# A change to a kernel

A Trainium2 kernel in raw Bass for eight cores. Each change is traced through the code before it is run; then its result is given, and at the end why.

## The inputs

From the reference program:

~~~python
D_MODEL = 1024
BATCH = 1
SEQ = 512
DEPTH = 1
HEAD_DIM = 64
ROPE_THETA = 10000.0
EPS = 1e-6
SWA_Q_HEADS = 8
SWA_KV_HEADS = 2
SWA_WINDOW = 128
SWA_BLOCK = 128
MOBA_HEADS = 8
MOBA_BLOCK = 256
MOBA_TOPK = 3
MOBA_Q_CHUNK = 16
GLA_HEADS = 4
GLA_DK = 64
GLA_DV = 128
GLA_GATE_RANK = 16
GLA_TAU = 16.0
GLA_CHUNK = 64
N_BRANCH = 3
SWA_WIDTH = SWA_Q_HEADS * HEAD_DIM
MOBA_WIDTH = MOBA_HEADS * HEAD_DIM
GLA_WIDTH = GLA_HEADS * GLA_DV
D_FF = -(-8 * D_MODEL // (3 * 256)) * 256
IN_SIZES = (
    SWA_Q_HEADS * HEAD_DIM, SWA_KV_HEADS * HEAD_DIM, SWA_KV_HEADS * HEAD_DIM,
    MOBA_HEADS * HEAD_DIM, MOBA_HEADS * HEAD_DIM, MOBA_HEADS * HEAD_DIM,
    GLA_HEADS * GLA_DK, GLA_HEADS * GLA_DK, GLA_HEADS * GLA_DV,
    GLA_GATE_RANK, GLA_HEADS * GLA_DV,
    N_BRANCH * D_MODEL,
)
D_IN = sum(IN_SIZES)
kernel_name = "hybrid_swa_moba_gla_block"
_drawn_inputs = setup_inputs
def setup_inputs(seed: int = 0) -> dict:
    key = jax.random.key(seed)
    ks = jax.random.split(key, 24)
    f32 = jnp.float32
    nrm = lambda k, shape, scale: jax.random.normal(k, shape, f32) * scale
    gain = lambda k, shape: 1.0 + 0.05 * jax.random.normal(k, shape, f32)
    return {
        "x": nrm(ks[0], (BATCH, SEQ, D_MODEL), 1.0),
        "positions": jnp.broadcast_to(jnp.arange(SEQ, dtype=jnp.int32), (BATCH, SEQ)),
        "attn_norm": gain(ks[1], (DEPTH, D_MODEL)),
        "w_in": nrm(ks[2], (DEPTH, D_MODEL, D_IN), D_MODEL ** -0.5),
        "swa_q_norm": gain(ks[3], (DEPTH, HEAD_DIM)),
        "swa_k_norm": gain(ks[4], (DEPTH, HEAD_DIM)),
        "swa_sinks": nrm(ks[5], (DEPTH, SWA_Q_HEADS), 0.5),
        "moba_q_norm": gain(ks[6], (DEPTH, HEAD_DIM)),
        "moba_k_norm": gain(ks[7], (DEPTH, HEAD_DIM)),
        "gla_w_alpha": nrm(ks[8], (DEPTH, GLA_GATE_RANK, GLA_HEADS * GLA_DK), GLA_GATE_RANK ** -0.5),
        "gla_b_alpha": nrm(ks[9], (DEPTH, GLA_HEADS * GLA_DK), 0.1),
        "gla_out_norm": gain(ks[10], (DEPTH, GLA_DV)),
        "w_branch_swa": nrm(ks[11], (DEPTH, SWA_WIDTH, D_MODEL), SWA_WIDTH ** -0.5),
        "w_branch_moba": nrm(ks[12], (DEPTH, MOBA_WIDTH, D_MODEL), MOBA_WIDTH ** -0.5),
        "w_branch_gla": nrm(ks[13], (DEPTH, GLA_WIDTH, D_MODEL), GLA_WIDTH ** -0.5),
        "w_out": nrm(ks[14], (DEPTH, D_MODEL, D_MODEL), D_MODEL ** -0.5),
        "ffn_norm": gain(ks[15], (DEPTH, D_MODEL)),
        "w_ffn_gate": nrm(ks[16], (DEPTH, D_MODEL, D_FF), D_MODEL ** -0.5),
        "w_ffn_up": nrm(ks[17], (DEPTH, D_MODEL, D_FF), D_MODEL ** -0.5),
        "w_ffn_down": nrm(ks[18], (DEPTH, D_FF, D_MODEL), D_FF ** -0.5),
    }
def setup_inputs(seed=0):
    import zlib
    import numpy as np
    out = dict(_drawn_inputs(seed))
    spreads = {}
    factors = {'swa_q_norm': 8.0,
     'swa_k_norm': 8.0,
     'swa_sinks': 200.0,
     'moba_q_norm': 8.0,
     'moba_k_norm': 8.0,
     'gla_b_alpha': 3.664,
     'gla_out_norm': 2.91}
    for name, (base, spread) in spreads.items():
        noise = np.random.default_rng([zlib.crc32(name.encode()), seed]).standard_normal(out[name].shape)
        drawn = base * np.exp(spread * noise) if base else spread * noise
        out[name] = __import__('jax').numpy.asarray(drawn.astype(out[name].dtype))
    for name, factor in factors.items():
        out[name] = (out[name] * factor).astype(out[name].dtype)
    return out
~~~

## The kernel

This version passes the check below. Parts that the changes do not touch are left out, as marked.

~~~python
from contextlib import ExitStack
import numpy as np
import concourse.bass as bass
from concourse import mybir
F32 = mybir.dt.float32
F32R = mybir.dt.float32r
BF16 = mybir.dt.bfloat16
I32 = mybir.dt.int32
ALU = mybir.AluOpType
ACT = mybir.ActivationFunctionType
AX_X = mybir.AxisListType.X
NCORES = 8
P = 128
D = 1024
S = 512
OWN = S // NCORES
T = S // P
K = D // P
HD = 64
HEADS = 8
KV = 2
PAIRS = HEADS // 2
GH, GDK, GDV = 4, 64, 128
GK = GH * GDK
RANK = 16
F = 2816
FH = F // 2
FK = F // P
WIN = 2 * P
EPS = 1e-6
NEG = -1e30
PAST = S - OWN
C_QA, C_KA, C_VA, C_QB, C_KB, C_VB = 0, 512, 640, 768, 1280, 1792
C_QG, C_KG, C_VG, C_LOW, C_R, C_GATE = 2304, 2560, 2816, 3328, 3344, 3856
KGA_W = GK + RANK
PANELS = [("kga", K, KGA_W, 4, (1, 1, 1, 1, 2, 2)), ("kb", K, 512, 4, 4), ("q", K, 1024, 0, 2), ("gate0", K, 1024, 0, 2),
# ... lines 37 to 40 left out
FW = [512, 512, FH - 1024]
# ... lines 42 to 44 left out
CHUNK = 8192
SLOTS = 13
SCRATCH = 256
MORE_SLOTS = [("rope", ("gate1", 2)), ("keys_T", ("gate1", 4)), ("linear_values", ("gate2", 4)), ("decays", ("gate2", 4)),
              ("first_rests", ("vb", 0)), ("first_rows", ("vb", 0)), ("last_rests", ("vb", K - 1)),
              ("last_rows", ("vb", K - 1)), ("probabilities", ("br2", 2))]
MORE_SLOT = {}
ALL_SLOTS = SLOTS
# ... lines 53 to 55 left out
def pieces(kt, per):
    sizes = per if isinstance(per, tuple) else [min(per, kt - k) for k in range(0, kt, per)]
    first = [sum(sizes[:n]) for n in range(len(sizes))]
    return list(zip(first, sizes))
CHUNKS = []
AT = {}
STEP = {}
DONE = {}
CHUNK_STEP = []
_n = _off = 0
for _name, _kt, _w, _blocks, _per in PANELS:
    _starts = dict(pieces(_kt, _per))
    for _k in range(_kt):
        if _k in _starts:
# ... lines 70 to 72 left out
            _off += P * _cols
        AT[_name, _k] = (len(CHUNKS) - 1, (_k - _first) * _w)
        if _k == _kt - 1 and _blocks:
            for _t in range(_blocks):
                _n += 1
# ... lines 78 to 82 left out
STREAM = _off
KV_STEPS = [(name, k, w) for name, kt, w, blocks, _ in PANELS if blocks for k in range(kt)]
KV_AT = {(name, k): n for n, (name, k, w) in enumerate(KV_STEPS)}
HI_RING = 4
PLACE = []
AT_ONCE = -1
# ... lines 89 to 91 left out
for _i in range(len(CHUNKS)):
    if not _free:
        _free.append((PLACE[_freed][0], _freed))
        _free += [(MORE_SLOT[name], _freed) for name, past in MORE_SLOTS if AT[past][0] == _freed]
        _freed += 1
    _s, _dep = _free.pop(0)
    _uses[_s] += 1
    PLACE.append((_s, _uses[_s], _dep))
HEAD = 16
X_PIECES = [(0, 1), (1, 2), (2, 3), (3, 4), (4, 6), (6, 8)]
X_PIECE = {k: n for n, (a, b) in enumerate(X_PIECES) for k in range(a, b)}
WARM_UP = 8
COLS = [slice(0, 256), slice(256, 512)]
HALVES_ORDER = [0, 1, 4, 5, 2, 3, 6, 7]
SS_Q = T * HEADS
Q_FG, Q_GQ, Q_GKB, Q_GKA, Q_SINK, Q_GLAG, NS = 0, 8, 72, 136, 200, 204, 208
def build_layer(nc, x_head, x_T, x_own, small_in, weights, out):
    ctx = ExitStack()
    with ctx:
        def sem(name):
            return ctx.enter_context(nc.semaphore(name))
        R_RING = 384
        assert nc.sbuf_base <= R_RING, nc.sbuf_base
        R_H = R_RING + SLOTS * CHUNK
        R_WHI = R_H + 2 * K * S * 4
        R_ROPE = R_WHI + HI_RING * 2048
        R_LA = R_ROPE + 8192
        R_KB = R_LA + 8192
        R_VG = R_KB + T * 512 * 4
        R_REST = R_VG + T * 512 * 4
        assert K * S * 2 == CHUNK
        def at(name, shape, dt, offset):
            return nc.alloc_sbuf_tensor_at(name, shape, dt, offset=offset)
        R_VB = R_REST
        R_KGA = R_VB + T * 512 * 4
        R_KT = R_KGA + T * GK * 4
# ... lines 128 to 151 left out
        invf = at("invf", [P, HD // 2], F32, R_LA + 4096 + 2560)
        x_all = at("x_all", [P, HEAD + K * S], F32, R_KB - HEAD * 4)
        xT = x_all[:, HEAD:].rearrange("p (k s) -> p k s", k=K)
        gcol, posi, unseen = x_all[:, 0:K], x_all[:, K:K + T + 1].bitcast(I32), x_all[:, K + T + 1:K + T + 2]
        kb = at("kb", [P, T, HEADS, HD], F32, R_KB)
        vg = at("vg", [P, T, 512], F32, R_VG)
        off = [R_REST]
        def small(name, shape, dt=F32):
            n = 1
            for v in shape[1:]:
                n *= v
            t = at(name, shape, dt, off[0])
            off[0] += -(-n * (2 if dt == BF16 else 4) // 32) * 32
            return t
        vb = small("vb", [P, T, HEADS, HD])
        sq_a = at("sq_a", [P, K // 2, S], F32, R_VB)
        sq_b = at("sq_b", [P, K // 2, S], F32, R_KT)
        la_h = at("la_h", [P, T + 2, GK], F32R, R_VB)
        la_l = at("la_l", [P, T + 2, GK], F32R, R_KT)
        act_f = at("act_f", [P, FH], F32, R_VB)
        th = at("th", [P, 512], F32, R_VB + FH * 4)
        kga = small("kga", [P, T, GK])
        osb = at("osb", [P, 2, GDV], F32, R_KGA)
        osq = at("osq", [P, 2, GDV], F32, R_KGA + 1024)
        ybT = at("ybT", [P, PAIRS, OWN], F32, R_KGA + 1024)
        tg1 = at("tg1", [P, 512], F32, R_KGA + 2048)
        vgo = at("vgo", [OWN, 2, GDV], F32, R_KGA)
        st = at("st", [P, 2, GDV], F32, R_KGA + 1024)
        kT = small("kT", [P, PAIRS, S])
        x_ab = at("x_ab", [P, 512], F32, off[0])
        kva = small("kva", [P, 2, 2 * P])
        R_KAT = off[0]
        kaT = small("kaT", [P, WIN])
        yaT = at("yaT", [P, PAIRS, OWN], F32, R_KAT)
        R_QT = off[0]
        qT = small("qT", [P, PAIRS, P])
        raw_m = at("raw_m", [P, 4, P], F32, R_QT)
        mT = at("mT", [P, K, OWN], F32, R_QT)
        qf = small("qf", [P, 512])
        hO = small("hO", [P, K, OWN])
        qex = small("qex", [P, 2 * GDK])
        qd = small("qd", [P, 2 * GDK])
        decT = small("decT", [P, 4, OWN])
        am = small("am", [P, 2, OWN])
        ctri = small("ctri", [P, OWN])
        R_LOW = off[0]
# ... lines 198 to 201 left out
        R_CTK = off[0]
# ... lines 203 to 213 left out
        mask_w = small("mask_w", [P, WIN], BF16)
        ident = small("ident", [P, P])
        identb = small("identb", [P, P], BF16)
        after_m = small("after_m", [P, P], F32R)
# ... lines 218 to 226 left out
        ry = small("ry", [P, 48])
        ru = small("ru", [P, 48])
        rr = small("rr", [P, 9])
        mx = small("mx", [P, 8])
        den = small("den", [P, 8])
        esk = small("esk", [P, PAIRS])
        tg0 = small("tg0", [P, 512])
        tg = [tg0[:, :], tg1[:, :], tg2[:, :]]
        assert off[0] <= nc.sbuf_top, off[0]
        qn = qf[:, :].rearrange("p (h d) -> p h d", d=HD)
        PS = ctx.enter_context(nc.psum_tensor("PS", [P, 8, 512], F32))
        w_landed = [sem(f"w_landed{s}") for s in range(ALL_SLOTS)]
        xT_landed = [sem(f"xT_landed{n}") for n in range(len(X_PIECES))]
        small_landed = sem("small_landed")
        r_ready, r2_ready = sem("r_ready"), sem("r2_ready")
        own_landed = sem("own_landed")
        out_landed = [sem(f"out_landed{n}") for n in range(2)]
        pe_steps = sem("pe_steps")
        hi_done, lo_done = sem("hi_done"), sem("lo_done")
        act_seq, dve_seq, pool_seq = sem("act_seq"), sem("dve_seq"), sem("pool_seq")
        consts, freqs, ones_set = sem("consts"), sem("freqs"), sem("ones_set")
        x_squared, hT_hi, hT_lo, hO_ready = (sem(n) for n in ("x_squared", "hT_hi", "hT_lo", "hO_ready"))
        sq_added, x_sums = sem("sq_added"), sem("x_sums")
        ang_ready, sin_done, tables_done = sem("ang_ready"), sem("sin_done"), sem("tables_done")
        kga_out, low_T, low_out, z_done, z_read = (sem(n) for n in ("kga_out", "low_T", "low_out", "z_done", "z_read"))
        soft_done, la_ready, la_rounded, la_split = (sem(n) for n in ("soft_done", "la_ready", "la_rounded", "la_split"))
        sums_done, decay_done, qdecay_out = (sem(n) for n in ("sums_done", "decay_done", "qdecay_out"))
        kdec_ready, qdec_ready, dec_T, dec_out = (sem(n) for n in ("kdec_ready", "qdec_ready", "dec_T", "dec_out"))
        kb_out, q_out, kva_out = sem("kb_out"), sem("q_out"), sem("kva_out")
        kb_roped, q_roped, ka_roped = sem("kb_roped"), sem("q_roped"), sem("ka_roped")
        kT_T, kT_out, qT_T, qT_out, kaT_out = (
# ... lines 258 to 275 left out
        BANK = {"q": 0, "gate0": 1, "gate1": 0, "rqg": 4, "gate2": 0, "br0": 4, "br2": 3, "br1": 7, "out": 3,
                "fg0": 4, "fu0": 5, "fg1": 6, "fu1": 7, "fg2": 0, "fu2": 1, "down0": 4, "down1": 5}
        KV_BANK = {"kga": (0, 1, 2, 3), "kb": (4, 5, 6, 7), "kva": (0, 0), "vg": (6, 7, 1, 5), "vb": (6, 7, 1, 5)}
        PM_BANK = (6, 7, 1, 5)
        PMT_BANK = (3, 0, 2, 4)
        PW_BANK = (2, 3)
        T_BANK = (2, 0)
        BANK2 = {"br1": 5, "out": 6}
        def rows_of(i, h):
            half = h if i < 2 else 1 - h
            return slice(half * OWN, (half + 1) * OWN)
        def slot_of(name, k, c0, c1):
            chunk, first = AT[name, k]
            return ring[PLACE[chunk][0]][:, first + c0:first + c1]
        def lo_of(name, k, w):
            chunk, first = AT[name, k]
            return ring_lo[PLACE[chunk][0]][:, first:first + w]
        def landed(engine, name, k):
            chunk, first = AT[name, k]
            if first == 0:
                s, use, _ = PLACE[chunk]
                engine.wait_ge(w_landed[s], 16 * use)
        @block.sync
        def _(sp_):
            def load_xT(n):
                k0, k1 = X_PIECES[n]
                if n == 0:
                    sp_.dma_start(x_all[:, 0:HEAD + S], x_head).then_inc(xT_landed[n], 16)
                else:
                    src = bass.AP(x_T.tensor, (k0 - 1) * P * S, [[(k1 - k0) * S, P], [1, (k1 - k0) * S]])
                    sp_.dma_start(xT[:, k0:k1, :].rearrange("p k s -> p (k s)"), src).then_inc(xT_landed[n], 16)
            load_xT(0)
            for i, (first, cols) in enumerate(CHUNKS):
                s, use, dep = PLACE[i]
                if dep != AT_ONCE:
                    sp_.wait_ge(pe_steps, CHUNK_STEP[dep])
                if dep == AT["vb", 0][0] and PLACE[i - 1][2] != dep:
                    sp_.dma_start(x_ab[:, :], x_own).then_inc(own_landed, 16)
                src = bass.AP(weights.tensor, first, [[cols, P], [1, cols]])
                sp_.dma_start(ring[s][:, 0:cols], src).then_inc(w_landed[s], 16)
                if i + 1 < len(X_PIECES):
                    load_xT(i + 1)
                if i == AT["kb", 0][0]:
                    sp_.dma_start(smalls[:, :], small_in).then_inc(small_landed, 16)
            for n, c in enumerate(COLS):
                sp_.wait_ge(y_final, n + 1)
                sp_.dma_start(out[:, c], x_ab[:, c]).then_inc(out_landed[n], 16)
            for n in range(2):
                sp_.wait_ge(out_landed[n], 16)
        @block.gpsimd
        def _(pool):
            G = nc.gpsimd
            seq = [0]
            def link(ins):
                seq[0] += 1
                ins.then_inc(pool_seq, 1)
                pool.wait_ge(pool_seq, seq[0])
            def keep(tile, op, base, step, mult, fill):
                n = tile.shape[1]
                return G.affine_select(out=tile, in_=tile, compare_op=op, fill=fill, base=base,
                                       pattern=[[step, n]], channel_multiplier=mult)
            link(G.memset(ident[:, :], 0.0))
            G.iota(column[:, :], pattern=[[1, S]], base=0, channel_multiplier=0, allow_small_or_imprecise_dtypes=True)
            keep(ident[:, :], ALU.not_equal, 0, -1, 1, 1.0).then_inc(consts, 1)
            after, own, past = raw_m[:, 0, :], raw_m[:, 1, :], raw_m[:, 3, :]
            G.memset(raw_m[:, 0:3, :], 1.0)
            G.memset(ctri[:, :], 1.0)
# ... lines 343 to 345 left out
            keep(after, ALU.is_gt, 0, -1, 1, 0.0)
            keep(own[:, 0:OWN], ALU.is_gt, 0, -1, 1, 0.0)
            keep(own[:, OWN:P], ALU.is_ge, OWN, 1, -1, 0.0)
            for d in (0, OWN, -OWN):
                link(keep(fold[:, :], ALU.not_equal, d, -1, 1, 1.0))
            link(G.memset(past[0:OWN, :], 1.0))
            link(G.memset(own[OWN:P, 0:OWN], 0.0))
            link(G.memset(own[0:OWN, OWN:P], 0.0))
            for h in range(2):
                link(keep(ctri[h * OWN:(h + 1) * OWN, :], ALU.is_ge, 0, 1, -1, 0.0))
            link(G.tensor_copy(identb[:, :], ident[:, :]))
            for n, m in enumerate((after_m, own_m, ones_r, past_m)):
                G.tensor_copy(m[:, :], raw_m[:, n, :])
            G.tensor_copy(cmask[:, :], ctri[:, :]).then_inc(consts, 1)
            pool.wait_ge(consts, 2)
            pool.wait_ge(xT_landed[0], 16)
            link(G.tensor_scalar(kmask[:, :], column[:, :], unseen, NEG, ALU.is_lt, ALU.mult))
            for h in range(2):
                rows = slice(h * OWN, (h + 1) * OWN)
                link(keep(kmask[rows, PAST:S], ALU.is_ge, 0, -1, 1, NEG))
            link(G.tensor_copy(mask_m[:, :], kmask[:, :]))
            for h in range(2):
                rows = slice(h * OWN, (h + 1) * OWN)
                link(keep(kmask[rows, S - WIN:S], ALU.is_gt, S - WIN - PAST + P, 1, -1, NEG))
            G.tensor_copy(mask_w[:, :], kmask[:, S - WIN:S]).then_inc(consts, 1)
        @block.scalar
        def _(act):
            A = nc.scalar.activation
            seq = [0]
            def link(ins):
                seq[0] += 1
                ins.then_inc(act_seq, 1)
                act.wait_ge(act_seq, seq[0])
            def round_hi(ns):
                for n in ns:
                    name, k, w = KV_STEPS[n]
                    landed(act, name, k)
                    if n >= HI_RING:
                        act.wait_ge(pe_steps, STEP[KV_STEPS[n - HI_RING][:2]])
                    A(whi[n % HI_RING][:, 0:w], slot_of(name, k, 0, w), ACT.Copy).then_inc(hi_done, 1)
            def steps(name):
                return range(KV_AT[name, 0], KV_AT[name, 0] + K)
            act.wait_ge(ones_set, 1)
            A(rr[:, 7:8], ones[:, 0:1], ACT.Copy)
            for k in range(K):
                act.wait_ge(xT_landed[X_PIECE[k]], 16)
                A(hT_h[:, k, :], xT[:, k, :], ACT.Copy, scale=gcol[:, k:k + 1]).then_inc(hT_hi, 1)
                round_hi(steps("kga")[k:k + 1])
            for k in range(K):
                if k % 2 == 0:
                    round_hi(steps("kb")[k // 2:k // 2 + 1])
                sq = sq_a[:, k, :] if k < K // 2 else sq_b[:, k - K // 2, :]
                A(sq, xT[:, k, :], ACT.Square).then_inc(x_squared, 1)
            act.wait_ge(ang_ready, 1)
            A(ang[:, 0:2, :, :], ang[:, 0:2, :, :], ACT.Sin).then_inc(sin_done, 1)
            round_hi(steps("kb")[K // 2:])
            act.wait_ge(r_ready, 1)
            act.wait_ge(hO_ready, 1)
            for t in range(T):
                act.wait_ge(pe_steps, DONE["kb", t])
                A(kb[:, t, :, :], PS[:, KV_BANK["kb"][t], :].rearrange("p (h d) -> p h d", d=HD), ACT.Copy,
                  scale=rr[:, t:t + 1])
                A(kb_sq[:, t, :], PS[:, KV_BANK["kb"][t], :], ACT.Square, scale=rr[:, t:t + 1]).then_inc(kb_out, 1)
            round_hi(steps("kva")[:4])
            act.wait_ge(pe_steps, DONE["q", 0])
            A(qf[:, :], PS[:, 0, :], ACT.Copy, scale=rr[:, 4:5]).then_inc(q_out, 1)
            act.wait_ge(z_read, 1)
            last = A(sp[:, :, :], PS[:, 4:8, 0:GK], ACT.Abs)
            link(last)
            link(A(sp[:, :, :], sp[:, :, :], ACT.Exp, scale=-1.0))
            A(sp[:, :, :], sp[:, :, :], ACT.Ln, bias=1.0).then_inc(soft_done, 1)
            round_hi(steps("kva")[4:])
            act.wait_ge(la_ready, 1)
            A(la_h[:, :, :], la[:, :, :], ACT.Copy).then_inc(la_rounded, 1)
            def gate(b):
                act.wait_ge(pe_steps, DONE[f"gate{b}", 0])
                A(tg[b], PS[:, BANK[f"gate{b}"], :], ACT.Tanh, scale=rr[:, 5:6]).then_inc(gate_out, 1)
            gate(0)
            act.wait_ge(pe_steps, DONE["kva", 1])
            for t in range(2):
                A(kva[:, t, :], PS[:, 0, t * 2 * P:(t + 1) * 2 * P], ACT.Copy,
                  scale=rr[:, T - 2 + t:T - 1 + t]).then_inc(kva_out, 1)
            round_hi(steps("vg")[:4])
# ... lines 429 to 438 left out
            for i in range(PAIRS):
                act.wait_ge(kT_T, i + 1)
                A(kT[:, i, :], PS[:, 2 + i % 2, :], ACT.Copy).then_inc(kT_out, 1)
            act.wait_ge(qT_T, 1)
            A(qT[:, :, :], PS[:, 0, :].rearrange("p (i n) -> p i n", i=PAIRS), ACT.Copy).then_inc(qT_out, 1)
            for t in range(T):
                act.wait_ge(pe_steps, DONE["vg", t])
                A(vg[:, t, :], PS[:, KV_BANK["vg"][t], :], ACT.Copy, scale=rr[:, t:t + 1]).then_inc(vg_out, 1)
            act.wait_ge(kdec_ready, 1)
            act.wait_ge(vg_out, T)
            A(vgo[:, :, :], vg[OWN:P, T - 1, :].rearrange("p (i e v) -> p i e v", e=2, v=GDV)[:, :, 0, :],
              ACT.Copy).then_inc(vgo_out, 1)
            round_hi(steps("vb")[:4])
            for n, i in enumerate((0, 2, 1, 3)):
                act.wait_ge(m_max, n + 1)
# ... lines 454 to 464 left out
            A(pwT[:, 0:2, :, :], PS[:, PW_BANK[0], :].rearrange("p (i t n) -> p i t n", i=2, t=2),
              ACT.Copy).then_inc(pw_out, 1)
            act.wait_ge(y_done, 1)
            A(yaT[:, :, :], PS[:, 4, 0:PAIRS * OWN].rearrange("p (i n) -> p i n", i=PAIRS),
              ACT.Copy).then_inc(y_out, 1)
            act.wait_ge(o_done, 1)
            for t, f in ((osb, ACT.Copy), (osq, ACT.Square)):
# ... lines 472 to 474 left out
            round_hi(steps("vb")[4:6])
# ... lines 476 to 479 left out
            round_hi(steps("vb")[6:])
            for i in (0, 2):
                act.wait_ge(pm_T, i + 1)
                A(pmT[:, i, :, :], PS[:, PMT_BANK[i], :].rearrange("p (t n) -> p t n", t=T), ACT.Copy).then_inc(pm_out, 1)
            for t in range(T):
                act.wait_ge(pe_steps, DONE["vb", t])
                A(vb[:, t, :, :], PS[:, KV_BANK["vb"][t], :].rearrange("p (h d) -> p h d", d=HD), ACT.Copy,
                  scale=rr[:, t:t + 1]).then_inc(vb_out, 1)
            for n in range(2):
                act.wait_ge(m_T, n + 1)
                rows = PS[:, T_BANK[n], 0:4 * OWN].rearrange("p (k h n) -> p k h n", h=2, n=OWN)
                for half in range(2):
                    k = 4 * half + 2 * n
                    A(mT[:, k:k + 2, :], rows[:, :, half, :], ACT.Copy, scale=0.5).then_inc(m_out, 1)
            act.wait_ge(x2_ready, 2)
            A(th[:, :], x_ab[:, :], ACT.Square, accum_out=ss[:, 0:1]).then_inc(x2_sq, 1)
            act.wait_ge(r2_ready, 1)
            for g in range(3):
# ... lines 498 to 502 left out
        def _(dve):
            V = nc.vector
            seq = [0]
            def link(ins):
                seq[0] += 1
                ins.then_inc(dve_seq, 1)
                dve.wait_ge(dve_seq, seq[0])
            FACTOR = 64 / 9
            def mean_square(rows, a, n, scale):
                link(V.tensor_scalar(rv[rows, a:n], ss[rows, a:n], FACTOR * scale, FACTOR * EPS, ALU.mult, ALU.add))
            def rsqrt(rows, a, n):
                v, y, u = rv[rows, a:n], ry[rows, a:n], ru[rows, a:n]
                link(V.tensor_scalar(y.bitcast(I32), v.bitcast(I32), 1, None, ALU.logical_shift_right))
                link(V.tensor_scalar(y.bitcast(I32), y.bitcast(I32), -1.0, float(0x5F3759DF), ALU.mult, ALU.add))
                link(V.tensor_tensor(u, y, y, ALU.mult))
                link(V.scalar_tensor_tensor(u, u, -0.5, v, ALU.mult, ALU.mult))
                link(V.scalar_tensor_tensor(y, u, 1.5, y, ALU.add, ALU.mult))
                link(V.tensor_tensor(u, y, y, ALU.mult))
                link(V.tensor_tensor(u, u, v, ALU.mult))
                link(V.scalar_tensor_tensor(u, u, -10 / 3, u, ALU.add, ALU.mult))
                link(V.scalar_tensor_tensor(y, u, 5.0, y, ALU.add, ALU.mult))
# ... lines 524 to 530 left out
            def split_lo(ns):
                for n in ns:
                    name, k, w = KV_STEPS[n]
                    dve.wait_ge(hi_done, n + 1)
                    V.tensor_tensor(lo_of(name, k, w), slot_of(name, k, 0, w), whi[n % HI_RING][:, 0:w].bitcast(F32),
                                    ALU.subtract).then_inc(lo_done, 1)
            def steps(name):
                return range(KV_AT[name, 0], KV_AT[name, 0] + K)
# ... lines 539 to 581 left out
            def rope(xs, a, b, ct, st_, n, heads, done, at_=0):
                full = [P, n, heads, HD]
                rs = ry[:, at_:at_ + n * heads].rearrange("p (t h) -> p t h", t=n).unsqueeze(3).to_broadcast(full)
                link(V.tensor_tensor(xs, xs, rs, ALU.mult))
                V.tensor_tensor(a, xs, ct.unsqueeze(2).to_broadcast(full), ALU.mult)
                link(V.tensor_tensor(b, xs, st_.unsqueeze(2).to_broadcast(full), ALU.mult))
                V.tensor_tensor(xs[:, :, :, 0:half], a[:, :, :, 0:half], b[:, :, :, half:HD], ALU.add)
                V.tensor_tensor(xs[:, :, :, half:HD], a[:, :, :, half:HD], b[:, :, :, 0:half],
                                ALU.add).then_inc(done, 1)
# ... lines 591 to 623 left out
            split_lo(steps("kva")[:4])
            dve.wait_ge(consts, 3)
            dve.wait_ge(z_done, 1)
            V.tensor_scalar(la[:, 0:T, :], PS[:, 4:8, 0:GK], 0.0, None, ALU.min).then_inc(z_read, 1)
# ... lines 628 to 638 left out
            split_lo(steps("kva")[4:])
            dve.wait_ge(la_rounded, 1)
            V.tensor_tensor(la_l[:, :, :], la[:, :, :], la_h[:, :, :].bitcast(F32), ALU.subtract).then_inc(la_split, 1)
            def rope_keys(n):
                t0 = 2 * n
                rope(kb[:, t0:t0 + 2, :, :], ropa[:, :, :, :], ropb[:, :, :, :], ctk[:, t0:t0 + 2, :],
                     stk[:, t0:t0 + 2, :], 2, HEADS, kb_roped, HEADS * t0)
                dve.wait_ge(kb_roped, n + 1)
# ... lines 647 to 695 left out
            V.tensor_copy(pwT[:, 2:4, :, :],
                          PS[:, PW_BANK[1], :].rearrange("p (i t n) -> p i t n", i=2, t=2)).then_inc(pw_out, 1)
            split_lo(steps("vb")[:4])
            dve.wait_ge(o_out, 1)
            link(V.reduce_sum(ss[:, 0:2], osq[:, :, :], AX_X))
# ... lines 701 to 707 left out
            V.scalar_tensor_tensor(qf[:, :], tg[0], 1.0, PS[:, BANK["br0"], :], ALU.add, ALU.mult).then_inc(br0_read, 1)
            split_lo(steps("vb")[4:])
            for i in (1, 3):
                dve.wait_ge(pm_T, i + 1)
# ... lines 712 to 715 left out
                          .rearrange("p (i n) -> p i n", i=PAIRS)).then_inc(y_out, 1)
            dve.wait_ge(gate_out, 3)
            dve.wait_ge(br0_read, 1)
            dve.wait_ge(pe_steps, DONE["br2", 0])
            link(V.scalar_tensor_tensor(mrg[:, :], tg[2], 1.0, PS[:, BANK["br2"], :], ALU.add, ALU.mult))
            link(V.tensor_tensor(mrg[:, :], mrg[:, :], qf[:, :], ALU.add))
            def half_whole(name, n):
                if n == 0:
                    dve.wait_ge(half_done[name], 1)
                    return PS[:, BANK[name], 0:256]
                dve.wait_ge(pe_steps, DONE[name, 0])
                return PS[:, BANK2[name], 0:256]
            for n, c in enumerate(COLS):
                link(V.scalar_tensor_tensor(qf[:, c], tg[1][:, c], 1.0, half_whole("br1", n), ALU.add, ALU.mult))
                V.tensor_tensor(mrg[:, c], mrg[:, c], qf[:, c], ALU.add).then_inc(merged, 1)
            dve.wait_ge(own_landed, 16)
            dve.wait_ge(m_T, 2)
            for n, c in enumerate(COLS):
                V.tensor_tensor(x_ab[:, c], x_ab[:, c], half_whole("out", n), ALU.add).then_inc(x2_ready, 1)
                dve.wait_ge(h2_T, n + 1)
                rows = PS[:, T_BANK[n], 0:4 * OWN].rearrange("p (k h n) -> p k h n", h=2, n=OWN)
                for half in range(2):
                    k = 4 * half + 2 * n
                    V.tensor_tensor(hO[:, k:k + 2, :], rows[:, :, half, :],
                                    sm[:, Q_FG + k:Q_FG + k + 2].unsqueeze(2).to_broadcast([P, 2, OWN]),
                                    ALU.mult).then_inc(h2_out, 1)
            dve.wait_ge(x2_sum, 1)
            link(V.tensor_scalar(rv[:, 0:1], PS[:, 1, 0:1], FACTOR / D, FACTOR * EPS, ALU.mult, ALU.add))
            rsqrt(every, 0, 1)
            V.tensor_scalar(rr[:, 7:8], ry[:, 0:1], 0.5, None, ALU.mult)
            V.scalar_tensor_tensor(rr[:, 8:9], ry[:, 0:1], 0.5, ry[:, 0:1], ALU.mult, ALU.mult).then_inc(r2_ready, 1)
# ... lines 747 to 762 left out
            for n, c in enumerate(COLS):
                dve.wait_ge(pe_steps, DONE[f"down{n}", 0])
                V.tensor_tensor(x_ab[:, c], x_ab[:, c], PS[:, BANK[f"down{n}"], 0:256], ALU.add).then_inc(y_final, 1)
        @block.tensor
        def _(pe):
            mm = nc.tensor.matmul
            tr = nc.tensor.transpose
            def kv_panel(name, blocks, free=None, before=None, rows_hi=None, rows_lo=None):
                w = next(p[2] for p in PANELS if p[0] == name)
                shared = len(blocks) == 2
                for k in range(K):
                    n = KV_AT[name, k]
                    if before:
                        before(k)
                    def product(j, part):
                        rows = slice(blocks[j] * P, (blocks[j] + 1) * P)
                        c0 = j * w if shared else 0
                        weights_ = lo_of(name, k, w) if part == 2 else whi[n % HI_RING][:, 0:w]
                        return mm(PS[:, KV_BANK[name][j], c0:c0 + w], (hT_l if part == 1 else hT_h)[:, k, rows], weights_,
                                  start=k == 0 and part == 0 and not (shared and j), stop=k == K - 1 and part == 2,
                                  skip_group_check=shared)
                    def wait_for(part):
                        if part == 0:
                            pe.wait_ge(hi_done, n + 1)
                            if rows_hi:
                                pe.wait_ge(rows_hi, k + 1)
                        if part == 1 and rows_lo:
                            pe.wait_ge(rows_lo, k + 1)
                        if part == 2:
                            pe.wait_ge(lo_done, n + 1)
                    if k < K - 1 and not (k == 0 and free):
                        for part in range(3):
                            wait_for(part)
                            for j in range(len(blocks)):
                                last = product(j, part)
                        last.then_inc(pe_steps, 1)
                        continue
                    for part in range(3):
                        wait_for(part)
                    for j in range(len(blocks)):
                        if k == 0:
                            free(j)
                        for part in range(3):
                            last = product(j, part)
                        if k == K - 1:
                            last.then_inc(pe_steps, 1)
                    if k == 0:
                        last.then_inc(pe_steps, 1)
            def pair_panel(name, rowsT, free=None, kt=K, ready=None, ks=None):
                w = next(p[2] for p in PANELS if p[0] == name)
                a = w // 2
                for k in ks or range(kt):
                    landed(pe, name, k)
                    if k == 0 and free:
                        free()
                    if ready:
                        ready(k)
                    lhs = rowsT[:, k, :]
                    mm(PS[0:OWN, BANK[name], 0:a], lhs, slot_of(name, k, 0, a), start=k == 0, stop=k == kt - 1)
                    mm(PS[OWN:P, BANK[name], 0:a], lhs, slot_of(name, k, a, w), start=k == 0,
                       stop=k == kt - 1).then_inc(pe_steps, 1)
            def half_panel(name, rowsT, n, ks, kt=K, ready=None):
                for k in ks:
                    landed(pe, name, k)
                    if ready:
                        ready(k)
                    lhs, bank = rowsT[:, k, :], BANK2[name] if n else BANK[name]
                    mm(PS[0:OWN, bank, 0:256], lhs, slot_of(name, k, 256 * n, 256 * n + 256), start=k == 0, stop=k == kt - 1)
                    last = mm(PS[OWN:P, bank, 0:256], lhs, slot_of(name, k, 512 + 256 * n, 768 + 256 * n), start=k == 0,
                              stop=k == kt - 1)
                    if n:
                        last.then_inc(pe_steps, 1)
                    elif k == kt - 1:
                        last.then_inc(half_done[name], 1)
            pe.wait_ge(ones_set, 1)
            for _ in range(WARM_UP):
                mm(PS[:, 7, 0:P], ones[:, :], ones[:, :], start=True, stop=True)
            kv_panel("kga", range(T), rows_hi=hT_hi, rows_lo=hT_lo)
            def sums_of_squares(k):
                if k != 5:
                    return
                pe.wait_ge(sq_added, 1)
                for t in range(T):
                    mm(PS[:, 0, KGA_W + t:KGA_W + t + 1], sq_a[:, 0, t * P:(t + 1) * P], ones[:, 0:1], start=True,
                       stop=True)
                for h in range(2):
                    last = mm(PS[h * OWN:(h + 1) * OWN, 0, KGA_W + T:KGA_W + T + 1], sq_a[:, 0, PAST:S], ones[:, 0:1],
                              start=True, stop=True)
                last.then_inc(x_sums, 1)
            kv_panel("kb", range(T), None, sums_of_squares)
            pe.wait_ge(kga_out, T + 1)
            pe.wait_ge(consts, 1)
            tr(PS[:, 1, 0:P], low[:, :, :].rearrange("p t r -> p (t r)"), ident[:, :]).then_inc(low_T, 1)
            pe.wait_ge(hO_ready, 1)
            pair_panel("q", hO)
            pe.wait_ge(low_out, 1)
            pe.wait_ge(small_landed, 16)
            pe.wait_ge(kb_out, T)
            for t in range(T):
                r = slice(32 * t, 32 * t + 32)
                last = mm(PS[:, 4 + t, 0:GK], alT[r, :], wal[r, :], start=True, stop=True)
            last.then_inc(z_done, 1)
            pair_panel("gate0", hO)
            kv_panel("kva", (T - 2, T - 1), lambda j: pe.wait_ge(q_out, 1))
            pair_panel("rqg", hO, free=lambda: pe.wait_ge(soft_done, 1))
            pe.wait_ge(la_split, 1)
            for t, terms in enumerate([[(after_m, 0), (ones_r, T + 1)], [(after_m, 1), (ones_r, T)],
                                       [(after_m, 2), (past_m, 3)], [(own_m, 3)]]):
                parts = [(m, part[:, u, :]) for m, u in terms for part in (la_h, la_l)]
                for n, (m, rows) in enumerate(parts):
# ... lines 873 to 876 left out
            def keys_T(pairs):
                pe.wait_ge(kb_roped, 2)
                for i in pairs:
                    if i < 2:
                        pe.wait_ge(decay_done, 1)
                    else:
                        pe.wait_ge(kT_out, i - 1)
                    for t in range(T):
                        last = tr(PS[:, 2 + i % 2, t * P:(t + 1) * P], kb[:, t, 2 * i:2 * i + 2, :]
                                  .rearrange("p h d -> p (h d)"), ident[:, :])
                    last.then_inc(kT_T, 1)
            def queries_T():
                pe.wait_ge(q_roped, 1)
                pe.wait_ge(kva_out, 2)
                for i in range(PAIRS):
                    last = tr(PS[:, 0, i * P:(i + 1) * P], qf[:, i * P:(i + 1) * P], ident[:, :])
                last.then_inc(qT_T, 1)
            def beside_linear_values(k):
                if k == 4:
                    keys_T((0, 1))
                if k == 5:
                    keys_T((2, 3))
                if k == 6:
                    queries_T()
            def linear_values_free(j):
                if j == 2:
                    pe.wait_ge(gate_out, 1)
                if j == 3:
                    pe.wait_ge(qdecay_out, 1)
            kv_panel("vg", range(T), linear_values_free, beside_linear_values)
            pair_panel("gate1", hO, free=lambda: pe.wait_ge(qT_out, 1), ks=range(0, 2))
            pe.wait_ge(r_read, 1)
            pe.wait_ge(ka_roped, 1)
            for t in range(2):
                tr(PS[:, 4, t * P:(t + 1) * P], kva[:, t, 0:P], ident[:, :])
            pe.wait_ge(qdec_ready, 1)
            pe.wait_ge(kdec_ready, 1)
# ... lines 914 to 918 left out
            pair_panel("gate1", hO, ks=range(2, 4))
            pe.wait_ge(consts, 3)
            pe.wait_ge(kT_out, PAIRS)
            pe.wait_ge(vg_out, T)
# ... lines 923 to 931 left out
            def window(i):
                return PS[:, PW_BANK[i // 2], (i % 2) * WIN:(i % 2 + 1) * WIN]
# ... lines 934 to 959 left out
            for i in range(PAIRS):
# ... lines 961 to 964 left out
                if i % 2:
                    last.then_inc(pw_T, 1)
            pair_panel("gate2", hO, free=lambda: pe.wait_ge(gate_out, 2), ks=range(0, 4))
            pe.wait_ge(pw_out, 2)
            pe.wait_ge(a_out, 1)
# ... lines 970 to 977 left out
            def own_out(h):
                return PS[(h // 2) * OWN:(h // 2 + 1) * OWN, 2 + h % 2, 0:GDV]
# ... lines 980 to 987 left out
            pair_panel("gate2", hO, ks=range(4, K))
            pair_panel("br0", yaT, kt=4, free=lambda: pe.wait_ge(y_out, 1))
            def probabilities_T(i):
                pe.wait_ge(m_probs, i + 1)
                for t in range(T):
                    last = tr(PS[:, PMT_BANK[i], t * P:(t + 1) * P], pm[:, i, t * P:(t + 1) * P], ident[:, :])
                last.then_inc(pm_T, 1)
            def beside_values(k):
# ... lines 996 to 1008 left out
                if k == 6:
                    pe.wait_ge(br0_read, 1)
                    probabilities_T(3)
            kv_panel("vb", range(T), lambda j: pe.wait_ge(m_exp, PAIRS), beside_values)
            pe.wait_ge(pm_out, PAIRS)
            pair_panel("br2", ycT, kt=4, ks=range(0, 2))
# ... lines 1015 to 1025 left out
            def rows_T(src, bank, n, c0=0, first=0):
                for j in range(first, n):
                    last = tr(PS[:, bank, j * P:(j + 1) * P], src[:, c0 + j * P:c0 + (j + 1) * P], ident[:, :])
                return last
            def merged_T(n):
                pe.wait_ge(merged, n + 1)
                rows_T(mrg, T_BANK[n], 2, 256 * n).then_inc(m_T, 1)
            def second_T(n):
                pe.wait_ge(x2_ready, n + 1)
                rows_T(x_ab, T_BANK[n], 2, 256 * n).then_inc(h2_T, 1)
            half_panel("br1", ybT, 0, range(0, 4), kt=4)
            half_panel("br1", ybT, 1, range(0, 2), kt=4)
# ... lines 1038 to 1051 left out
            def hidden_T(g):
                pe.wait_ge(f_ready, g + 1)
                if g == 2:
                    pe.wait_ge(f_out, 1)
                rows_T(act_f, 2 + g % 2, FW[g] // P, 512 * g).then_inc(f_T, 1)
            def second_ready(k):
                if k == 0:
                    pe.wait_ge(h2_out, 2)
                if k == 1:
                    second_T(1)
                if k == 4:
                    pe.wait_ge(h2_out, 4)
# ... lines 1064 to 1069 left out
            pair_panel("fu1", hO_halves)
            pair_panel("fg2", hO_halves)
            hidden_T(1)
            pair_panel("fu2", hO_halves)
            def hidden_ready(k):
                if k == 0:
                    pe.wait_ge(f_out, 1)
                if k == 8:
                    hidden_T(2)
                    pe.wait_ge(f_out, 2)
                if k == 16:
                    pe.wait_ge(f_out, 3)
            pair_panel("down0", OrderedRows(aT, DOWN_ORDER), kt=FK, ready=hidden_ready)
            pair_panel("down1", OrderedRows(aT, DOWN_ORDER), kt=FK)
class OrderedRows:
    def __init__(self, tile, order):
        self.tile, self.order = tile, order
    def __getitem__(self, key):
        return self.tile[key[0], self.order[key[1]], key[2]]
DOWN_ORDER = [h * 11 + j for g in (range(0, 4), range(4, 8), range(8, 11)) for h in range(2) for j in g]
def head_order(w):
    return w.reshape(-1, 2, PAIRS, HD).transpose(0, 2, 1, 3).reshape(-1, HEADS * HD)
def stream(w_in, branches, w_out, w_gate, w_up, w_down):
    cols = lambda a, n: w_in[:, a:a + n]
    panel = {
        "kga": np.concatenate([cols(C_KG, GK), cols(C_LOW, RANK)], 1),
        "kb": head_order(cols(C_KB, 512)),
        "q": np.concatenate([head_order(cols(C_QA, 512)), head_order(cols(C_QB, 512))], 1),
        "kva": cols(C_KA, 2 * P),
        "vg": cols(C_VG, 512),
        "rqg": np.concatenate([cols(a + h * n, n) for h in range(2) for a, n in ((C_R, 2 * GDV), (C_QG, 2 * GDK))], 1),
        "vb": head_order(cols(C_VB, 512)),
        "out": w_out.reshape(K, P, D)[HALVES_ORDER].reshape(D, D),
            }
    for b in range(3):
        panel[f"gate{b}"] = cols(C_GATE + b * D, D)
        w = branches[b]
        panel[f"br{b}"] = w if b == 2 else w.reshape(2, PAIRS, HD, D).transpose(1, 0, 2, 3).reshape(512, D)
    c = 0
    for g, w in enumerate(FW):
        for n, m in (("fg", w_gate), ("fu", w_up)):
            rows = m.reshape(K, P, F)[HALVES_ORDER].reshape(D, F)
            panel[f"{n}{g}"] = np.concatenate([rows[:, c:c + w], rows[:, FH + c:FH + c + w]], 1)
        c += w
    rows = w_down.reshape(FK, P, D)[DOWN_ORDER].reshape(F, D)
    for n, c in enumerate(COLS):
        panel[f"down{n}"] = np.concatenate([rows[:, c], rows[:, 512 + c.start:512 + c.stop]], 1)
    parts = []
    for name, kt, w, _, per in PANELS:
        for k, n in pieces(kt, per):
            parts.append(panel[name][k * P:(k + n) * P].reshape(n, P, w).transpose(1, 0, 2).reshape(-1))
    return np.concatenate(parts)
def build_program():
    nc = bass.Bass("TRN2", target_bir_lowering=False, dynamic_dma_scratch_size=SCRATCH)
    def arg(name, shape, dt=F32, kind="ExternalInput"):
        return nc.dram_tensor(name, shape, dt, kind=kind).ap()
    build_layer(nc, arg("in_x_head", [P, HEAD + S]), arg("in_x_T", [(K - 1) * P * S]), arg("in_x_own", [P, 512]),
                arg("in_small", [P, NS + GK]), arg("in_weights", [STREAM]), arg("out", [P, 512], kind="ExternalOutput"))
    return nc
def kernel(x, positions, attn_norm, w_in, swa_q_norm, swa_k_norm, swa_sinks, moba_q_norm, moba_k_norm,
           gla_w_alpha, gla_b_alpha, gla_out_norm, w_branch_swa, w_branch_moba, w_branch_gla, w_out,
           ffn_norm, w_ffn_gate, w_ffn_up, w_ffn_down):
    from concourse.bass_utils import run_bass_kernel_spmd
    a = lambda v: np.ascontiguousarray(np.asarray(v))
    rows = lambda v, n: np.repeat(a(v).reshape(1, -1), n, 0)
    x, positions = a(x)[0], a(positions)[0]
    weights = stream(a(w_in)[0], [a(w_branch_swa)[0], a(w_branch_moba)[0], a(w_branch_gla)[0]], a(w_out)[0],
                     a(w_ffn_gate)[0], a(w_ffn_up)[0], a(w_ffn_down)[0])
    halves = lambda v: np.repeat(a(v).reshape(2, -1), OWN, 0)
    sinks = halves(swa_sinks)
    sinks[:, 2:] = sinks[::-1, 2:]
    packed = np.concatenate([
        a(ffn_norm).reshape(K, P).T, np.concatenate([rows(swa_q_norm, OWN), rows(moba_q_norm, OWN)], 0),
        rows(moba_k_norm, P), rows(swa_k_norm, P), sinks, a(gla_out_norm).reshape(P, 1),
        np.zeros((P, 3), np.float32)], 1)
    w_alpha = np.zeros((T, 32, GK), np.float32)
    w_alpha[:, 0] = a(gla_b_alpha)[0]
    w_alpha[:, 32 - RANK:] = a(gla_w_alpha)[0]
    w_alpha = w_alpha.reshape(P, GK)
    x_padded = np.concatenate([np.zeros((PAST, D), x.dtype), x], 0)
    pos_padded = np.concatenate([np.zeros((PAST,), positions.dtype), positions], 0)
    maps = []
    for c in range(NCORES):
        own = slice(c * OWN, (c + 1) * OWN)
        seen = slice(c * OWN, c * OWN + S)
        pos = np.concatenate([pos_padded[seen].reshape(T, P), np.tile(positions[own], 2).reshape(1, P)], 0)
        x_T = x_padded[seen].T.reshape(K, P, S)
        head = np.concatenate([a(attn_norm).reshape(K, P).T, a(pos.T).astype(np.int32).view(np.float32),
                               np.full((P, HEAD - K - T - 1), PAST - c * OWN, np.float32), x_T[0]], 1)
        pieces = [x_T[k0:k1].transpose(1, 0, 2).reshape(-1) for k0, k1 in X_PIECES[1:]]
        maps.append({
            "in_x_head": a(head), "in_x_T": np.concatenate(pieces),
            "in_x_own": a(x[own].reshape(OWN, 2, 512).transpose(1, 0, 2).reshape(P, 512)),
            "in_small": np.concatenate([packed, w_alpha], 1), "in_weights": weights})
    res = run_bass_kernel_spmd(build_program(), maps, core_ids=list(range(NCORES)))
    out = np.empty((1, S, D), np.float32)
    for c in range(NCORES):
        out[0, c * OWN:(c + 1) * OWN] = res.results[c]["out"].reshape(2, OWN, 512).transpose(1, 0, 2).reshape(OWN, D)
    return out
~~~

## The check

Each version is built for the chip and then run in the instruction-level simulator with its race detector on. The run must end, and the outputs must be finite and agree with the reference within bounds. A version can fail by a data race, a semaphore race, a deadlock, NaN or inf, wrong values, a read of memory that it has not written, or a refusal by the build. The simulator fills memory that was never written with NaN and refuses most reads of bytes that still belong to an earlier tile.

## Change 1, to the kernel above

~~~diff
--- before.py
+++ after.py
@@ -105,7 +105,7 @@
 HALVES_ORDER = [0, 1, 4, 5, 2, 3, 6, 7]
 SS_Q = T * HEADS
 Q_FG, Q_GQ, Q_GKB, Q_GKA, Q_SINK, Q_GLAG, NS = 0, 8, 72, 136, 200, 204, 208
-def build_layer(nc, x_head, x_T, x_own, small_in, weights, out):
+def build_layer(nc, x_head, x_T, small_in, weights, out):
     ctx = ExitStack()
     with ctx:
         def sem(name):
@@ -178,8 +178,8 @@
         vgo = at("vgo", [OWN, 2, GDV], F32, R_KGA)
         st = at("st", [P, 2, GDV], F32, R_KGA + 1024)
         kT = small("kT", [P, PAIRS, S])
-        x_ab = at("x_ab", [P, 512], F32, off[0])
-        kva = small("kva", [P, 2, 2 * P])
+        kva = at("kva", [P, 2, 2 * P], F32, R_VB + 6144)
+        x_ab = small("x_ab", [P, 512])
         R_KAT = off[0]
         kaT = small("kaT", [P, WIN])
         yaT = at("yaT", [P, PAIRS, OWN], F32, R_KAT)
@@ -239,7 +239,7 @@
         xT_landed = [sem(f"xT_landed{n}") for n in range(len(X_PIECES))]
         small_landed = sem("small_landed")
         r_ready, r2_ready = sem("r_ready"), sem("r2_ready")
-        own_landed = sem("own_landed")
+        x_own_T, x_own_out = sem("x_own_T"), sem("x_own_out")
         out_landed = [sem(f"out_landed{n}") for n in range(2)]
         pe_steps = sem("pe_steps")
         hi_done, lo_done = sem("hi_done"), sem("lo_done")
@@ -309,8 +309,6 @@
                 s, use, dep = PLACE[i]
                 if dep != AT_ONCE:
                     sp_.wait_ge(pe_steps, CHUNK_STEP[dep])
-                if dep == AT["vb", 0][0] and PLACE[i - 1][2] != dep:
-                    sp_.dma_start(x_ab[:, :], x_own).then_inc(own_landed, 16)
                 src = bass.AP(weights.tensor, first, [[cols, P], [1, cols]])
                 sp_.dma_start(ring[s][:, 0:cols], src).then_inc(w_landed[s], 16)
                 if i + 1 < len(X_PIECES):
@@ -399,6 +397,8 @@
             act.wait_ge(ang_ready, 1)
             A(ang[:, 0:2, :, :], ang[:, 0:2, :, :], ACT.Sin).then_inc(sin_done, 1)
             round_hi(steps("kb")[K // 2:])
+            act.wait_ge(x_own_T, 1)
+            A(x_ab[:, :].rearrange("p (j n) -> p j n", j=4), PS[:, 0:4, 3 * P:4 * P], ACT.Copy).then_inc(x_own_out, 1)
             act.wait_ge(r_ready, 1)
             act.wait_ge(hO_ready, 1)
             for t in range(T):
@@ -728,7 +728,7 @@
             for n, c in enumerate(COLS):
                 link(V.scalar_tensor_tensor(qf[:, c], tg[1][:, c], 1.0, half_whole("br1", n), ALU.add, ALU.mult))
                 V.tensor_tensor(mrg[:, c], mrg[:, c], qf[:, c], ALU.add).then_inc(merged, 1)
-            dve.wait_ge(own_landed, 16)
+            dve.wait_ge(x_own_out, 1)
             dve.wait_ge(m_T, 2)
             for n, c in enumerate(COLS):
                 V.tensor_tensor(x_ab[:, c], x_ab[:, c], half_whole("out", n), ALU.add).then_inc(x2_ready, 1)
@@ -838,7 +838,15 @@
             for _ in range(WARM_UP):
                 mm(PS[:, 7, 0:P], ones[:, :], ones[:, :], start=True, stop=True)
             kv_panel("kga", range(T), rows_hi=hT_hi, rows_lo=hT_lo)
+            def own_rows_T():
+                pe.wait_ge(consts, 1)
+                for j in range(4):
+                    tr(PS[:, j, 3 * P:4 * P], xT[:, 4 + j, PAST - OWN:S], ident[:, :])
+                    last = tr(PS[0:OWN, j, 3 * P:4 * P], xT[:, j, PAST:S], ident[:, :])
+                last.then_inc(x_own_T, 1)
             def sums_of_squares(k):
+                if k == 1:
+                    own_rows_T()
                 if k != 5:
                     return
                 pe.wait_ge(sq_added, 1)
@@ -854,7 +862,7 @@
             pe.wait_ge(consts, 1)
             tr(PS[:, 1, 0:P], low[:, :, :].rearrange("p t r -> p (t r)"), ident[:, :]).then_inc(low_T, 1)
             pe.wait_ge(hO_ready, 1)
-            pair_panel("q", hO)
+            pair_panel("q", hO, free=lambda: pe.wait_ge(x_own_out, 1))
             pe.wait_ge(low_out, 1)
             pe.wait_ge(small_landed, 16)
             pe.wait_ge(kb_out, T)
@@ -1123,7 +1131,7 @@
     nc = bass.Bass("TRN2", target_bir_lowering=False, dynamic_dma_scratch_size=SCRATCH)
     def arg(name, shape, dt=F32, kind="ExternalInput"):
         return nc.dram_tensor(name, shape, dt, kind=kind).ap()
-    build_layer(nc, arg("in_x_head", [P, HEAD + S]), arg("in_x_T", [(K - 1) * P * S]), arg("in_x_own", [P, 512]),
+    build_layer(nc, arg("in_x_head", [P, HEAD + S]), arg("in_x_T", [(K - 1) * P * S]),
                 arg("in_small", [P, NS + GK]), arg("in_weights", [STREAM]), arg("out", [P, 512], kind="ExternalOutput"))
     return nc
 def kernel(x, positions, attn_norm, w_in, swa_q_norm, swa_k_norm, swa_sinks, moba_q_norm, moba_k_norm,
@@ -1159,7 +1167,6 @@
         pieces = [x_T[k0:k1].transpose(1, 0, 2).reshape(-1) for k0, k1 in X_PIECES[1:]]
         maps.append({
             "in_x_head": a(head), "in_x_T": np.concatenate(pieces),
-            "in_x_own": a(x[own].reshape(OWN, 2, 512).transpose(1, 0, 2).reshape(P, 512)),
             "in_small": np.concatenate([packed, w_alpha], 1), "in_weights": weights})
     res = run_bass_kernel_spmd(build_program(), maps, core_ids=list(range(NCORES)))
     out = np.empty((1, S, D), np.float32)
~~~

### Trace

1. The hunks in order.
   - `build_layer` loses the parameter `x_own`.
   - `kva` moves to `R_VB + 6144`, and `x_ab` takes the `small` place after `kT`.
   - `own_landed` goes; `x_own_T` and `x_own_out` come.
   - The sync queue loses the DMA into `x_ab`.
   - ScalarE gains a copy from `PS[:, 0:4, 384:512]` into `x_ab` after `round_hi(steps("kb")[K // 2:])`.
   - VectorE waits on `x_own_out` before the `out` addition.
   - TensorE gains `own_rows_T`: eight transposes into banks 0 to 3, called at k = 1 of `kb`.
   - Panel `q` gains a `free` that waits for `x_own_out`.
   - The argument and the map entry `in_x_own` are removed.

2. Interface. The parameter, the `arg` and the map key go together. The only DMA naming `x_own` and the only wait on `own_landed` go too. No name is left dangling.

3. Space. `kva` is 2·256·4 = 2048 bytes and `x_ab` is 512·4 = 2048 bytes, so `off[0]` advances as before and `R_KAT` is unchanged. `kva` covers bytes 6144 to 8191 of the 8192-byte `vb`.

4. Does `kva` meet another tenant of `R_VB`?
   - `la_h` is 6·256·4 = 6144 bytes and ends exactly where `kva` begins.
   - `sq_a[:, 3, :]` occupies those bytes. ScalarE writes it before `x_squared`, and TensorE waits for `sq_added` at k = 5 of `kb`. ScalarE writes `kva` only after `DONE["kva", 1]`, a later TensorE step.
   - `vb` is written after `DONE["vb", t]`, and ScalarE has by then waited for `y_done`, the window output.
   - `th` covers 5632 to 7679, but only after `x2_ready`.
   - Some aliases are in left-out lines, which are not guessed at. The printed tenants are ordered.

5. Are the right values transposed? `PAST` = 448 and `OWN` = 64. For j = 0, `xT[:, 4, 384:512]` gives 128 output rows, of which rows 64 to 127 are the own tokens for columns 512 to 639. Then `xT[:, 0, 448:512]` overwrites rows 0 to 63 with columns 0 to 127. For j = 3 the row chunks are 7 and 3. The copy puts block j at columns 128j, so `x_ab` holds half 0 in rows 0 to 63 and half 1 in rows 64 to 127, as `x[own].reshape(OWN, 2, 512).transpose(1, 0, 2)` did. The two writes to one bank are on TensorE, whose matmuls the Trainium skill's TensorE page says start and complete in program order. Values agree.

6. Who writes the inputs first? `consts` ≥ 1 covers `ident`. TensorE has passed `rows_hi` up to 8 in `kga`, and each `hT_hi` increment follows ScalarE's `xT_landed` wait, so all of `xT` is there. `kb` overwrites part of `xT` only after `DONE["kb", t]`, later on TensorE. The operands are all fp32, from SBUF into PSUM. This is closed.

7. Do the transposes damage accumulations? `kga` holds columns 0 to 271 of banks 0 to 3 and is finished. The open `kb` groups are in banks 4 to 7. A start flag clears bits, not data, so `kga` survives. The sums go to columns 272 to 276 of bank 0, apart from 384 to 511.

8. Could there be a deadlock? ScalarE waits for `x_own_T` after rounding `kb` steps 4 to 7. The last of these, n = 15, needs `pe_steps` through n = 11, which is `kb` k = 3, and the transposes precede k = 1. TensorE waits for `x_own_out` only at `q`, and `kb` needs no more from ScalarE by then. There is no cycle. Each new semaphore has a single increment, so no wait is ambiguous.

9. What may TensorE do while ScalarE performs the new copy? The copy reads columns 384 to 511 of banks 0 to 3 on 128 partitions and ends with `x_own_out`. The next TensorE writes to those banks come at k = 5: `pe.wait_ge(sq_added, 1)`, then `mm(PS[:, 0, KGA_W + t:KGA_W + t + 1], ...)` for t = 0 to 3, and two more into `PS[h * OWN:(h + 1) * OWN, 0, ...]`. Bank 0 is common, on every quadrant.

10. Does anything order these? Before k = 5, TensorE has waited for `hi_done` ≥ 13 and `lo_done` ≥ 13 from k = 4, plus `sq_added`. ScalarE's copy comes after its increment of `hi_done` to 16. Even a wait for 16 would not cover the copy, whose only signal is `x_own_out`. That is awaited at two places, `q`'s `free` and VectorE's late `out` addition, both after k = 5. `sq_added` is VectorE's and unchanged; it cannot depend on the new semaphore. In the other direction, the copy waits for `x_own_T` and, through the ring, for step k = 3, neither of which covers k = 5. The copy and the six sums are therefore unordered.

11. Do different columns excuse it? The Trainium skill's PSUM page says that two engines on one bank and 32-partition quadrant collide even at disjoint columns, a read against a TensorE write included. It advises guarding by bank and quadrant rather than by address. The kernel does so elsewhere: `br1` and `out` put their second halves in `BANK2`, and ScalarE's `Abs` waits for `z_read` although both sides only read.

12. Further overlaps. `low_T` writes bank 1 after `kga_out` and `consts`, with no wait on `x_own_out`. Whether `kga_out` orders it depends on left-out lines. The `q` write to bank 0 is covered by its `free`.

13. Forecast. The layout, the values and the progress of the queues hold. What is met first is the bank 0 conflict between ScalarE's copy of the own rows and TensorE's sums of squares at `kb` k = 5. No semaphore orders it on any schedule. It remains possible that the copy ends before the sums in simulated time, if only real overlap is reported. A data race by PSUM bank is expected.

Verdict before the run: it fails with a data race (chance of passing: 29 in 100).

### Result

The version failed with a data race.

~~~text
PsumBankConflict: PSUM bank conflict (core 0): PE WRITE(PS) and the earlier Activation READ(PS) both use PSUM bank 0, partitions 0-31, and nothing orders them: the earlier instruction is Activation instruction #35 and engine PE is only synchronized with Activation instructions through #31.
Prior Instruction I-473 : ACT Activation out=[dt.float32@x_ab_129_set:[[512, 128], [1, 512]]] in=[dt.float32@PS_set+384:[[4096, 128], [512, 4], [1, 128]], 0, 1, 0] func=ActivationFunctionType.Copy  update:S[x_own_out]++1
Current Instruction I-1357 :  PE Matmult out=[dt.float32@PS_set+272:[[4096, 128], [1, 1]]] in=[dt.float32@ones_161_set:[[128, 128], [1, 1]], dt.float32@sq_a_114_set:[[2048, 128], [1, 128]]] start_tensor_calc=True stop_tensor_calc=True tile_size=(128, 128) tile_position=(0, 0) 
~~~

## Trying a fix

Steps 9 and 10 found this fault: I-473 is the own-rows copy (Activation #35), I-1357 the first sum, at column 272 of bank 0. PE is synchronized only through #31. TensorE must await `x_own_out` before the sums; that also orders step 12's `low_T`.

~~~diff
--- before.py
+++ after.py
@@ -850,4 +850,5 @@
                 if k != 5:
                     return
+                pe.wait_ge(x_own_out, 1)
                 pe.wait_ge(sq_added, 1)
                 for t in range(T):
~~~

The sums and every later TensorE write to banks 0 to 3 now follow ScalarE's copy. No cycle arises: the copy needs `x_own_T` from k = 1 and, through the ring, step k = 3, both issued before k = 5. Each count stays one. The remaining risk is a hidden fault: a VectorE read of the `kga` results in these banks, likely after `x_sums` and then ordered, or a left-out tenant of the moved `kva`. A pass is more likely. Chance of passing: 82 in 100.

The patched version passed the check.

The run confirms that waiting for `x_own_out` before the sums clears the reported conflict and closes no cycle; the patched version was not run on a chip. The patch cures the fault by real ordering. It gives up an overlap: the sums and the rest of `kb` from k = 5 now wait for ScalarE's last `kb` roundings and the copy. The same wait in `q`'s `free` is now redundant. The forecast's `kga` reads were a guess at left-out lines.

## Why change 1 failed

The rule goes by bank and partition quadrant, whatever the columns; the message applies it, and the Trainium skill's PSUM page gives it. Before the change the own rows came by DMA into `x_ab`, so no ScalarE copy of them read PSUM beside the sums.

A chip could be harmed: that page measures a TensorE write against a ScalarE read of one bank and quadrant, overlapping in time, as `PSUM_COLLISION` with mostly wrong read data.

The trace in hindsight. The forecast was right, by the right cause. Steps 9 and 10 decided it, and they hold. Step 10 rests partly on `sq_added`, whose increment is in left-out lines; the message settles it. Step 4's unseen aliases and step 12's doubt about `low_T` in bank 1 are not named by the message. In the patched version `low_T` follows the wait at k = 5, so it is covered there, and the check reported nothing at the unseen aliases.

To carry over. When a copy out of PSUM is added, list every access by another engine, read or write, to a bank and partition quadrant that it reads, at any column. For each, find what puts it before or after the copy. If it comes after, that is a wait on the copy's own semaphore or on a signal that can come only once the copy is done.
